# A change to a kernel

A Trainium2 kernel in raw Bass. Each change is traced through the code before it is run; then its result is given, and at the end why.

## The inputs

From the reference program:

~~~python
D_MODEL = 1024
BATCH = 1
SEQ = 1024
DEPTH = 1
N_MEM = 256
EPS = 1e-6
NEG_INF = -1e30
Q_BLOCK = 128
MLA_HEADS = 8
MLA_NOPE = 64
MLA_ROPE = 32
MLA_V = 64
MLA_Q_RANK = 256
MLA_KV_RANK = 128
ROPE_THETA = 10000.0
NSA_HEADS = 8
NSA_KV_GROUPS = 2
NSA_HD = 64
CMP_LEN = 32
CMP_STRIDE = 16
CMP_HIDDEN = 128
SLC_LEN = 64
SLC_TOPK = 16
WIN = 512
FORCE_SCORE = 1e9
REL_BUCKETS = 32
REL_MAX_EXACT = 16
REL_MAX_DIST = 512
MEM_HEADS = 4
MEM_HD = 64
N_EXPERTS = 32
TOP_K = 4
D_FF = 1024
SWIGLU_LIMIT = 7.0
SWIGLU_ALPHA = 1.702
MOE_BLOCK = 128
D_MIX = MLA_HEADS * MLA_V + NSA_HEADS * NSA_HD
IN_SPLIT_SIZES = (MLA_Q_RANK, MLA_KV_RANK, MLA_ROPE, NSA_HEADS * NSA_HD) + (NSA_KV_GROUPS * NSA_HD,) * 6 + (3 * NSA_HEADS,)
IN_COLS = sum(IN_SPLIT_SIZES)
kernel_name = "hymba_mla_nsa_t5bias_memxattn_gptoss_moe"
~~~

The reference program's inputs, by name, type and shape:

~~~text
x: float32 [1, 1024, 1024]
mem: float32 [1, 256, 1024]
g_attn_norm: float32 [1, 1024]
w_in: float32 [1, 1024, 1720]
g_cq: float32 [1, 256]
w_uq: float32 [1, 256, 768]
g_ckv: float32 [1, 128]
w_ukv: float32 [1, 128, 1024]
g_q_mla: float32 [1, 96]
g_k_mla: float32 [1, 96]
cmp_k_pos: float32 [1, 32, 64]
cmp_k_w1: float32 [1, 32, 64, 128]
cmp_k_w2: float32 [1, 128, 64]
cmp_v_pos: float32 [1, 32, 64]
cmp_v_w1: float32 [1, 32, 64, 128]
cmp_v_w2: float32 [1, 128, 64]
g_q_nsa: float32 [1, 64]
g_k_nsa: float32 [1, 64]
rel_table: float32 [32, 8]
g_out_mla: float32 [1, 512]
g_out_nsa: float32 [1, 512]
w_out: float32 [1, 1024, 1024]
g_mem_norm: float32 [1, 1024]
g_mem_src: float32 [1, 1024]
w_mq: float32 [1, 1024, 256]
w_mkv: float32 [1, 1024, 512]
g_mq: float32 [1, 64]
g_mk: float32 [1, 64]
w_mo: float32 [1, 256, 1024]
g_moe_norm: float32 [1, 1024]
router_w: float32 [1, 1024, 32]
router_b: float32 [1, 32]
w_gate_up: float32 [1, 32, 1024, 2048]
b_gate_up: float32 [1, 32, 2048]
w_down: float32 [1, 32, 1024, 1024]
b_down: float32 [1, 32, 1024]
~~~

## The kernel

This version passes the check below. Parts that the changes do not touch are left out, as marked.

~~~python
from contextlib import ExitStack
import numpy as np
import concourse.bass as bass
from concourse import mybir
F32 = mybir.dt.float32
U32 = mybir.dt.uint32
I32 = mybir.dt.int32
ALU = mybir.AluOpType
ACT = mybir.ActivationFunctionType
AX = mybir.AxisListType
P = 128
D = 1024
S = 1024
NT = S // P
KD = D // P
EPS = 1e-6
NEG = -1e30
HM, NOPE, ROPE, VD = 8, 64, 32, 64
QK = NOPE + ROPE
QR, KVR = 256, 128
HN, G, HD = 8, 2, 64
HPG = HN // G
CMP_LEN, CMP_STRIDE, CMP_HID = 32, 16, 128
NCMP = (S - CMP_LEN) // CMP_STRIDE + 1
WIN = 512
BUCKETS, MAX_EXACT, MAX_DIST = 32, 16, 512
N_MEM, MH, MHD = 256, 4, 64
NE, TOPK, FF = 32, 4, 1024
# ... lines 29 to 32 left out
C_KC, C_VC, C_KS, C_VS, C_KW, C_VW, C_GT = 928, 1056, 1184, 1312, 1440, 1568, 1696
REV = S + P
PASS = 256
NPASS = NE + (S * TOPK - NE) // PASS
NOBODY = 1 << 20
CAP = S
CREDIT = 8
# ... lines 40 to 43 left out
    def __init__(self, eng, sem, turn=0, per=0):
        self.eng, self.sem, self.base, self.per, self.n = eng, sem, turn * per, per, 0
# ... lines 46 to 51 left out
def bcast(ap, shape):
    return ap.to_broadcast(shape)
# ... lines 54 to 57 left out
def add_tools(nc, e, ctx):
    e.sb = lambda n, s, d=F32: ctx.enter_context(nc.sbuf_tensor(n, s, d))
    e.sems, e.plain_sems = [], []
    def sem(name):
        e.sems.append(nc.alloc_semaphore(name=name))
        return e.sems[-1]
    def dma_sem(name):
        e.plain_sems.append(nc.alloc_semaphore(name=name))
        return e.plain_sems[-1]
# ... lines 67 to 69 left out
    e.dma_sem = dma_sem
    ctx.callback(clear_all)
# ... lines 72 to 88 stand in the diff
        sp.dma_start(e.gx_m[:, :], e.g_mem_src[0].rearrange("(k p) -> p k", p=P)).then_inc(e.memory_in, 16)
def load_project_weights(nc, e, sp):
    for dst, src in ((e.ident_a[:, :], e.c_ident), (e.w_in_t[:, :, :], e.w_in[0].rearrange("(k p) n -> p k n", p=P)),
# ... lines 92 to 108 stand in the diff
        onehot = sb("onehot", [BUCKETS, REV])
# ... lines 110 to 120 stand in the diff
                give_credit(pool, e.sems)
            @block.sync
            def _(sp):
                sp.dma_start(onehot[:, :], e.c_onehot).then_inc(s_in, 16)
                sp.dma_start(negrow[:, :], e.c_negrow).then_inc(s_in, 16)
                sp.dma_start(negwin[:, :], e.c_negwin).then_inc(s_in, 16)
                sp.dma_start(ident[:, :], e.c_ident).then_inc(s_in, 16)
                sp.dma_start(bgu[:, :], e.b_gate_up[0]).then_inc(s_in, 16)
                sp.wait_ge(s_tab, CREDIT + 1)
# ... lines 130 to 139 stand in the diff
                dve.wait_ge(s_in, CREDIT + 16 * 6)
                for k, neg in enumerate((negrow, negwin)):
                    dve.wait_ge(s_rows, CREDIT + k + 1)
                    dve.tensor_tensor(rev[:, k, :].rearrange("h (c n) -> h c n", c=3), ps[0:HN + 1, 0:3, 0:REV // 3],
                                      neg[:, :].rearrange("h (c n) -> h c n", c=3), ALU.add).then_inc(s_rowsum, 1)
                dve.wait_ge(s_rows, CREDIT + 3)
                dve.tensor_copy(e.bgT[:, :, :].rearrange("p (b j) n -> p b j n", b=4),
                                ps[:, 4:8, 0:4 * NE].rearrange("p b (j n) -> p b j n", n=NE)).then_inc(s_rowsum, 1)
            @block.tensor
            def _(pe):
                pe.wait_ge(s_in, CREDIT + 16 * 6)
                for k in range(2):
                    if k:
                        pe.wait_ge(s_rowsum, CREDIT + 1)
                    for c in range(3):
                        mm = pe.matmul(ps[0:HN + 1, c, 0:REV // 3], table[:, :], onehot[:, c * (REV // 3):(c + 1) * (REV // 3)],
                                       start=True, stop=True)
                    mm.then_inc(s_rows, 1)
                for half in range(2):
                    for j in range(8):
                        n = half * 8 + j
                        mm = pe.transpose(ps[:, 4 + n // 4, (n % 4) * NE:(n % 4 + 1) * NE],
                                          bgu[:, 2 * P * j + half:2 * P * (j + 1):2], ident[0:NE, 0:NE])
                mm.then_inc(s_rows, 1)
def stage_project(nc, e):
    with ExitStack() as ctx:
        sb, sem, ps = add_tools(nc, e, ctx)
        def pair(name, shape):
            return [sb(name + str(b), shape) for b in range(2)]
# ... lines 169 to 176 stand in the diff
        hT = pair("hT_a", [P, KD, P])
        pr = pair("pr", [P, IN_COLS])
        st1 = pair("st1", [P, 14])
        cn = pair("cn", [P, 384])
        cT = pair("cT", [P, 3, P])
        qk = pair("qk", [P, 2 * HM, QK])
# ... lines 183 to 188 left out
        qkT = pair("qkT", [QK, 2 * HM, P])
        nT = pair("nT", [P, 8, P])
        s_ssq, s_std, s_xn, s_xT, s_hT = (sem("a_" + n) for n in ("ssq", "std", "xn", "xT", "hT"))
        s_pr, s_prA, s_prD, s_st1, s_std1, s_cn, s_cT, s_cTd = (sem("a_" + n) for n in ("proj", "projA", "projD", "st1", "std1", "cn", "cT", "cTd"))
# ... lines 193 to 205 stand in the diff
                        pool.dma_start(x[b][:, :], e.x[0, bass.ds((2 * u + b) * P, P), :]).then_inc(s_x, 16)
                    pool.wait_ge(s_qk, CREDIT + 2 * u)
                    hold(pool, e.pool_passed)
                    for b in range(2):
# ... lines 210 to 215 stand in the diff
                        t = 2 * u + b
# ... lines 217 to 238 left out
            def _(act):
# ... lines 240 to 280 left out
            def _(dve):
                dve.memset(eps[:, :], EPS).then_inc(s_eps, 1)
                dve.wait_ge(e.project_in, 16 * N_PROJECT)
                with dve.Fori(0, NT // 2) as u:
# ... lines 285 to 331 left out
                    for b in range(2):
                        t = 2 * u + b
                        dve.wait_ge(s_up, CREDIT + t + 1)
                        kv = ps[:, 4 * b + 2:4 * b + 4, :].rearrange("p c (n d) -> p c n d", d=NOPE + VD)
                        ch(dve.tensor_copy(qk[b][:, HM:, 0:NOPE].rearrange("p (c n) d -> p c n d", c=2), kv[:, :, :, 0:NOPE]))
                        dve.tensor_copy(v_m[b][:, :, :].rearrange("p (c n) d -> p c n d", c=2), kv[:, :, :, NOPE:]).then_inc(s_upD, 1)
# ... lines 338 to 340 left out
                        dve.tensor_reduce(st2[b][:, :], sqk, AX.X, ALU.add).then_inc(s_st2, 1)
                    for b in range(2):
                        t = 2 * u + b
                        dve.wait_ge(s_std2, CREDIT + t + 1)
# ... lines 345 to 351 stand in the diff
                        x1, x2 = qk[b][:, :, NOPE:NOPE + 16], qk[b][:, :, NOPE + 16:]
                        cos, sin = (bcast(trig[b][:, a:a + 16].unsqueeze(1), [P, 16, 16]) for a in (0, 16))
# ... lines 354 to 357 left out
                        dve.tensor_tensor(x2, ra[b][:, 2, :, :], ra[b][:, 3, :, :], ALU.add).then_inc(s_qk, 1)
# ... lines 359 to 365 left out
            def _(pe):
                pe.wait_ge(e.project_in, 16 * N_PROJECT)
                with pe.Fori(0, NT // 2) as u:
# ... lines 369 to 400 left out
                    for b in range(2):
# ... lines 402 to 404 left out
                        for j in range(8):
                            src = nq[b][:, j * P:(j + 1) * P] if j < 6 else pr[b][:, C_KC + (j - 6) * P:C_KC + (j - 5) * P]
# ... lines 407 to 415 left out
def stage_compress(nc, e):
    with ExitStack() as ctx:
        sb, sem, ps = add_tools(nc, e, ctx)
        ident = sb("ident_c", [P, P])
# ... lines 420 to 425 left out
        gk = sb("gk", [P, HD])
        eps = sb("eps_c", [P, 1])
# ... lines 428 to 430 left out
        sq = sb("sq_c", [NCMP, G, HD])
        st = sb("st_c", [NCMP, G])
        kT = sb("kT_c", [HD, G, NCMP])
        s_in, s_ps, s_dv, s_act, s_out = (sem("c_" + n) for n in ("in", "pe", "dve", "act", "stored"))
        with nc.Block() as block:
            @block.gpsimd
            def _(pool):
                give_credit(pool, e.sems)
            @block.sync
            def _(sp):
                sp.dma_start(ident[:, :], e.c_ident).then_inc(s_in, 16)
                sp.dma_start(gk[:, :], e.g_k_nsa[0].partition_broadcast(P)).then_inc(s_in, 16)
                for i in range(2):
                    for g in range(G):
                        sp.dma_start(kcT[:, i, g, :], e.d_cn[i, g * HD:(g + 1) * HD, :]).then_inc(s_in, 16)
                for i, (a, b, c) in enumerate(((e.cmp_k_w1, e.cmp_k_w2, e.cmp_k_pos), (e.cmp_v_w1, e.cmp_v_w2, e.cmp_v_pos))):
                    sp.dma_start(w1[:, i, :, :], a[0].rearrange("l d f -> d l f")).then_inc(s_in, 16)
                    sp.dma_start(w2[:, i, :], b[0]).then_inc(s_in, 16)
                    sp.dma_start(pos[:, i, :], c[0]).then_inc(s_in, 16)
                sp.wait_ge(s_dv, CREDIT + 11)
                sp.dma_start(e.d_ck.rearrange("g d n -> d g n"), kT[:, :, :]).then_inc(s_out, 16)
                sp.dma_start(e.d_cv.rearrange("g n d -> n g d"), cc[:, G:, :]).then_inc(s_out, 16)
                sp.wait_ge(s_out, CREDIT + 32)
# ... lines 454 to 477 left out
            def _(act):
                for i in range(2):
                    act.wait_ge(s_dv, CREDIT + 4 + 2 * i)
                    act.activation(hid[:, i, :], u[:, i, :], ACT.Gelu_apprx_tanh).then_inc(s_act, 1)
                act.wait_ge(s_dv, CREDIT + 9)
                act.activation(st[:, :], st[:, :], ACT.Sqrt, bias=eps[0:NCMP, 0:1], scale=1.0 / HD).then_inc(s_act, 1)
# ... lines 484 to 486 left out
                def step(ins):
                    ins.then_inc(s_dv, 1)
                    n[0] += 1
                    dve.wait_ge(s_dv, CREDIT + n[0])
# ... lines 491 to 510 left out
def stage_attend(nc, e):
# ... lines 512 to 526 left out
    with ExitStack() as ctx:
        sb, sem, ps = add_tools(nc, e, ctx)
        plain = e.dma_sem
        ident = sb("ident_t", [P, P])
# ... lines 531 to 533 left out
        kn = sb("kn", [P, 2, 2, S])
# ... lines 535 to 544 left out
        s_c, s_gate, s_set = plain("t_const"), plain("t_gates"), plain("t_set")
# ... lines 546 to 568 left out
        with nc.Block() as block:
            @block.gpsimd
            def _(pool):
                pool.memset(sc[:, :, :, :], 0.0).then_inc(s_set, 1)
            @block.sync
            def _(sp):
# ... lines 575 to 601 left out
                sp.dma_start(ident[:, :], e.c_ident).then_inc(s_c, 16)
                sp.wait_ge(e.rev_copied, 16)
                sp.dma_start(mstrip[:, :], e.bias_rows(0, HN, 0, S)).then_inc(s_c, 16)
                sp.dma_start(cvalid[:, :], e.c_cvalid).then_inc(s_c, 16)
                load_mla(0)
# ... lines 607 to 612 stand in the diff
                        load_nsa(hp + 2)
# ... lines 614 to 619 left out
            def _(pe):
# ... lines 621 to 727 left out
            def _(dve):
                n = [0]
                def step(ins):
                    ins.then_inc(s_dch, 1)
                    n[0] += 1
                    dve.wait_ge(s_dch, n[0])
# ... lines 734 to 749 left out
                def copies(u, g):
                    for h in range(2):
                        if not by_scalar(h, g) and g < TURNS[u + 1] - TURNS[u]:
                            dst, src = copy_probs(dve, u, h, g)
# ... lines 754 to 792 left out
def stage_memory(nc, e):
    with ExitStack() as ctx:
        sb, sem, ps = add_tools(nc, e, ctx)
# ... lines 796 to 880 stand in the diff
        g_q, rb, iota, ebase = sb("g_q", [P, MHD]), sb("rb", [P, NE]), sb("iota", [P, NE]), sb("ebase", [P, NE])
        eps = sb("eps_x", [P, 1])
        tok = sb("tok", [P, NT, TOPK, 2], U32)
        x, y, h3 = e.x3, sb("y_x", [P, 2, D]), sb("h3_x", [P, 2, D])
# ... lines 885 to 889 left out
        pr, pT = sb("pr_x", [P, MH, N_MEM]), sb("pT_x", [P, 2 * MH, P])
        mx, rs = sb("mx_x", [P, NT, MH]), sb("rs_x", [P, NT, MH])
        o, oT = sb("o_x", [P, MH, MHD]), sb("oT_x", [P, 2, P])
        lg, m8, i8, i8f = sb("lg", [P, NT, NE]), sb("m8", [P, NT, 8]), sb("i8", [P, NT, 8], U32), sb("i8f", [P, NT, 8])
# ... lines 894 to 907 stand in the diff
        with nc.Block() as block:
            @block.sync
            def _(sp):
                def load(k):
                    if k >= 2:
                        sp.wait_ge(m["yT"], C + k - 1)
                    sp.dma_start(y[:, k % 2, :], e.d_y[k * P:(k + 1) * P, :]).then_inc(s_y[k % 2], 16)
                    sp.dma_start(x[:, k % NX, :], e.x[0, k * P:(k + 1) * P, :]).then_inc(s_x[k % NX], 16)
                load(0)
# ... lines 917 to 930 stand in the diff
                                 (ebase[:, :], e.c_ebase.partition_broadcast(P)),
                                 (tok[:, :, :, :], e.c_tok.rearrange("(t p) k o -> p t k o", p=P))):
# ... lines 933 to 939 stand in the diff
                        sp.dma_start(e.d_h3[c * P:(c + 1) * P, :], h3[:, c % 2, :]).then_inc(s_h3st[c % 2], 16)
                for i in range(2):
                    sp.wait_ge(s_h3st[i], C + 16 * (NT // 2))
            @block.gpsimd
            def _(pool):
                give_credit(pool, e.sems)
                pool.memset(e.cnt[:, :], 0.0).then_inc(s_set, 1)
                pool.memset(eps[:, :], EPS).then_inc(s_set, 1)
                pool.wait_ge(s_rest, C + 16 * N_REST)
                for d in range(NT):
                    pool.wait_ge(m["slot"], C + d + 1)
                    for k in range(TOPK):
                        pool.indirect_dma_start(out=e.d_tok, out_offset=bass.IndirectOffsetOnAxis(ap=slot[:, d, k:k + 1], axis=0),
                                                in_=tok[:, d, k, :], in_offset=None).then_inc(s_sc, 16)
                pool.wait_ge(s_sc, 64 * NT)
            @block.scalar
            def _(act):
                n = [0]
                def step(ins):
                    ins.then_inc(s_ak, 1)
                    n[0] += 1
                    act.wait_ge(s_ak, C + n[0])
# ... lines 962 to 968 left out
                for t in range(NT + DEEP - 1):
# ... lines 970 to 982 left out
                    if b is not None:
                        act.wait_ge(m["mx"], C + b + 1)
                        for j in range(MH):
                            act.activation(pr[:, j, :], ps[:, 4 + j % 2, (j // 2) * N_MEM:(j // 2 + 1) * N_MEM], ACT.Exp, bias=mx[:, b, j:j + 1],
                                           accum_out=rs[:, b, j:j + 1]).then_inc(m["p"], 1)
# ... lines 988 to 992 left out
            def _(dve):
                n = [0]
                def step(ins):
                    ins.then_inc(s_dv, 1)
                    n[0] += 1
                    dve.wait_ge(s_dv, C + n[0])
# ... lines 999 to 1002 left out
                def turned(dst, src, gain):
# ... lines 1004 to 1008 left out
                def normed_y(k):
                    wait("ssy", k)
                    step(dve.reciprocal(sy[:, k, :], sy[:, k, :]))
                    dve.tensor_tensor(halves(y[:, k % 2, :]), halves(y[:, k % 2, :]), bcast(sy[:, k, :].unsqueeze(2), [P, 2, 512]), ALU.mult).then_inc(m["yn"], 1)
# ... lines 1013 to 1019 stand in the diff
                    if a is not None:
                        wait("yT", a)
                        turned(yT[:, :, :], ps[:, 0:2, :], g_o[:, :]).then_inc(m["yTd"], 1)
                    if b is not None:
# ... lines 1024 to 1026 left out
                        dve.tensor_reduce(sq4[:, b, :], qsq[:, :, :], AX.X, ALU.add).then_inc(m["qsum"], 1)
# ... lines 1028 to 1039 left out
                        dve.tensor_scalar(gs[:, d, 0:1], m8[:, d, 0:1], -1.0, None, ALU.mult).then_inc(m["gx"], 1)
# ... lines 1041 to 1088 left out
                    if d is not None:
                        wait("bd", d)
                        dve.tensor_tensor(halves(x[:, d % NX, :]), ps[:, 2:4, :], halves(x[:, d % NX, :]), ALU.add).then_inc(m["x3"], 1)
                    if c is not None:
                        wait("mo", c)
                        dve.tensor_tensor(halves(x[:, c % NX, :]), ps[:, 0:2, :], halves(x[:, c % NX, :]), ALU.add).then_inc(m["x2"], 1)
                    if a is not None:
                        wait("h2T", a)
                        turned(h2T[:, :, :], ps[:, 2:4, :], g_m[:, :]).then_inc(m["h2Td"], 1)
# ... lines 1098 to 1103 stand in the diff
                        dve.scalar_tensor_tensor(h3[:, c % 2, :], x[:, c % NX, :], s2[:, c:c + 1], g_e[:, :], ALU.mult, ALU.mult).then_inc(m["h3"], 1)
            @block.tensor
            def _(pe):
                def wait(name, k, per=1):
                    if k is not None and k >= 0:
                        pe.wait_ge(m[name], C + per * (min(k, NT - 1) + 1))
# ... lines 1110 to 1117 left out
                pe.wait_ge(s_first, C + 16 * N_FIRST)
                for t in range(NT + DEEP - 1):
# ... lines 1120 to 1123 left out
                        turn(y[:, a % 2, :], 0).then_inc(m["yT"], 1)
                    if b is not None:
# ... lines 1126 to 1132 stand in the diff
                        wait("p", t - 2, MH)
                        turn(h3[:, d % 2, :], 4).then_inc(m["h3T"], 1)
                    if a is not None:
                        wait("yTd", a)
# ... lines 1137 to 1147 stand in the diff
                        wait("yTd", t)
                        wait("x2", t - 3)
                        for j in range(2 * MH):
                            mm = pe.transpose(ps[:, j // 4, (j % 4) * P:(j % 4 + 1) * P], pr[:, j // 2, (j % 2) * P:(j % 2 + 1) * P], ident[:, :])
# ... lines 1152 to 1189 left out
                            mm = pe.matmul(ps[:, 2 + c2, :], gmT[:, :], bdown[:, c2 * 512:(c2 + 1) * 512], start=True, stop=True)
                        mm.then_inc(m["bd"], 1)
# ... lines 1192 to 1197 stand in the diff
                        wait("h2", a)
                        wait("x3", t - 3)
                        turn(h2[:, :], 2).then_inc(m["h2T"], 1)
def stage_plan(nc, e):
    with ExitStack() as ctx:
        sb, sem, ps = add_tools(nc, e, ctx)
# ... lines 1204 to 1206 left out
        plan = sb("plan_f", [P, 4], I32)
        s_in, s_dv, s_out = sem("p_in"), sem("p_dve"), sem("p_out")
        with nc.Block() as block:
            @block.gpsimd
            def _(pool):
                give_credit(pool, e.sems)
            @block.sync
            def _(sp):
                sp.dma_start(iota[:, :], e.c_iota.partition_broadcast(P)).then_inc(s_in, 16)
                sp.dma_start(pidx[:, :], e.c_pidx).then_inc(s_in, 16)
                sp.wait_ge(s_dv, CREDIT + 25)
                sp.dma_start(e.d_plan.rearrange("(p n) -> p n", n=4), plan[:, :]).then_inc(s_out, 16)
                sp.wait_ge(s_out, CREDIT + 16)
                sp.dma_start(e.plan[:, :], e.d_plan.rearrange("(o n) -> o n", o=1)).then_inc(s_out, 16)
                sp.wait_ge(s_out, CREDIT + 32)
            @block.vector
            def _(dve):
                n = [0]
                def step(ins):
                    ins.then_inc(s_dv, 1)
                    n[0] += 1
                    dve.wait_ge(s_dv, CREDIT + n[0])
# ... lines 1229 to 1252 left out
def stage_experts(nc, e):
    with ExitStack() as ctx:
        sb, sem, ps = add_tools(nc, e, ctx)
        NCH = 4
# ... lines 1257 to 1263 stand in the diff
        gg, ss, uu = (sb(n, [P, 2, PASS]) for n in ("gg", "ss", "uu"))
        aT = sb("aT", [P, JD, PASS])
        ys = sb("ys_e", [P, 2, D])
        s_id, s_src, s_dst, s_xT, s_xTc, s_xset = (sem("e_" + n) for n in
            ("ident", "source_rows", "target_rows", "rowsT", "rowsT_copied", "rows_set"))
        s_x, s_st = e.dma_sem("e_rows"), e.dma_sem("e_stored")
        s_wg = [sem(f"e_wg{c}") for c in range(NCH)]
        s_wd = [sem(f"e_wd{c}") for c in range(NCH)]
# ... lines 1272 to 1274 left out
        s_yr, s_sum, s_free, s_out = [e.dma_sem(f"f_in{b}") for b in range(NCH)], e.dma_sem("f_sum"), e.dma_sem("f_read"), e.dma_sem("f_stored")
# ... lines 1276 to 1299 left out
        with nc.Block() as block:
            @block.sync
            def _(sp):
# ... lines 1303 to 1325 left out
            def _(pool):
# ... lines 1327 to 1442 left out
            def _(pe):
# ... lines 1444 to 1492 left out
def program(nc, e):
    with ExitStack() as ctx:
        keep = lambda n, s, d=F32: ctx.enter_context(nc.sbuf_tensor(n, s, d))
        e.bgT = keep("bgT", [P, 16, NE])
# ... lines 1497 to 1503 stand in the diff
        e.d_qm, e.d_km, e.d_vm = d("d_qm", [HM, QK, S]), d("d_km", [HM, QK, S]), d("d_vm", [HM, S, VD])
        e.d_qn_flat = d("d_qn", [HN, HD, S])
# ... lines 1506 to 1510 left out
        e.d_y, e.d_h3 = d("d_y", [S, D]), d("d_h3", [S, D])
        e.d_tok, e.d_ys, e.d_plan = d("d_tok", [NE * CAP, 2], U32), d("d_ys", [S * TOPK, D]), d("d_plan", [4 * P], I32)
# ... lines 1513 to 1519 stand in the diff
                memory_tiles(nc, e, lambda n, s, d=F32: memory.enter_context(nc.sbuf_tensor(n, s, d)))
                stage_setup(nc, e)
# ... lines 1522 to 1528 stand in the diff
        stage_experts(nc, e)
def shape_constants():
    dist = (S - 1) - np.arange(REV)
# ... lines 1532 to 1567 left out
    e.x, e.mem, e.g_attn_norm, e.w_in, e.g_cq, e.w_uq = (dram[n] for n in 'x mem g_attn_norm w_in g_cq w_uq'.split())
    e.g_ckv, e.w_ukv, e.g_q_mla, e.g_k_mla, e.cmp_k_pos, e.cmp_k_w1 = (dram[n] for n in 'g_ckv w_ukv g_q_mla g_k_mla cmp_k_pos cmp_k_w1'.split())
    e.cmp_k_w2, e.cmp_v_pos, e.cmp_v_w1, e.cmp_v_w2, e.g_q_nsa, e.g_k_nsa = (dram[n] for n in 'cmp_k_w2 cmp_v_pos cmp_v_w1 cmp_v_w2 g_q_nsa g_k_nsa'.split())
    e.rel_table, e.g_out_mla, e.g_out_nsa, e.w_out, e.g_mem_norm, e.g_mem_src = (dram[n] for n in 'rel_table g_out_mla g_out_nsa w_out g_mem_norm g_mem_src'.split())
    e.w_mq, e.w_mkv, e.g_mq, e.g_mk, e.w_mo, e.g_moe_norm = (dram[n] for n in 'w_mq w_mkv g_mq g_mk w_mo g_moe_norm'.split())
    e.router_w, e.router_b, e.w_gate_up, e.b_gate_up, e.w_down, e.b_down = (dram[n] for n in 'router_w router_b w_gate_up b_gate_up w_down b_down'.split())
    e.c_onehot, e.c_negrow, e.c_negwin, e.c_ident, e.c_before = (dram[n] for n in 'c_onehot c_negrow c_negwin c_ident c_before'.split())
    e.c_ones, e.c_trig, e.c_inv_d, e.c_post, e.c_post2, e.c_cvalid = (dram[n] for n in 'c_ones c_trig c_inv_d c_post c_post2 c_cvalid'.split())
# ... lines 1576 to 1580 left out
~~~

## The check

Each version is built for the chip and then run in the instruction-level simulator with its race detector on. The run must end, and the outputs must be finite and agree with the reference within bounds. A version can fail by a data race, a semaphore race, a deadlock, NaN or inf, wrong values, a read of memory that it has not written, or a refusal by the build. The simulator fills memory that was never written with NaN and refuses most reads of bytes that still belong to an earlier tile.

## Change 1, to the kernel above

~~~diff
--- before.py
+++ after.py
@@ -72,17 +72,19 @@
     e.sem = sem
     e.ps = ctx.enter_context(nc.psum_tensor("ps" + str(nc.next_id()), [P, 8, 512], F32))
     return e.sb, e.sem, e.ps
-N_MEMORY, N_PROJECT = 5, 28
+N_MEMORY, N_PROJECT = 5, 14
 def front_tiles(nc, e, keep):
     e.w_in_t, e.w_uq_t, e.w_ukv_t = keep("w_in", [P, KD, IN_COLS]), keep("w_uq", [P, 2, HM * QK]), keep("w_ukv", [P, HM * (NOPE + VD)])
     e.ident_a, e.g_x, e.g_c = keep("ident_a", [P, P]), keep("g_x", [P, KD]), keep("g_c", [P, 3])
-    e.g_qk, e.g_qn, e.g_kn = keep("g_qk", [P, 2 * HM, QK]), keep("g_qn", [P, HD]), keep("g_kn", [P, HD])
+    e.g_qk, e.g_qn, e.g_kn = keep("g_qk", [P, 2, QK]), keep("g_qn", [P, HD]), keep("g_kn", [P, HD])
     e.inv_d, e.post, e.post2 = keep("inv_d", [P, 14]), keep("post", [P, 14]), keep("post2", [P, 16])
+    e.x_t, e.trig_t = [keep("x_a" + str(b), [P, D]) for b in range(2)], [keep("trig" + str(b), [P, ROPE]) for b in range(2)]
+    e.rev = keep("rev", [HN + 1, 2, REV])
 def memory_tiles(nc, e, keep):
     e.ident_m, e.w_mkv_t, e.mem_t = keep("ident_m", [P, P]), keep("w_mkv", [P, KD, 2 * MH * MHD]), keep("m", [P, N_MEM // P, D])
     e.gx_m, e.gk_m = keep("gx_m", [P, KD]), keep("gk_m", [P, MHD])
 def load_memory(nc, e, sp):
-    for dst, src in ((e.ident_m[:, :], e.c_ident), (e.mem_t[:, :, :], e.mem[0].rearrange("(t p) d -> p t d", p=P)),
+    for dst, src in ((e.mem_t[:, :, :], e.mem[0].rearrange("(t p) d -> p t d", p=P)), (e.ident_m[:, :], e.c_ident),
                      (e.w_mkv_t[:, :, :], e.w_mkv[0].rearrange("(k p) n -> p k n", p=P)), (e.gk_m[:, :], e.g_mk[0].partition_broadcast(P))):
         sp.dma_start(dst, src).then_inc(e.memory_in, 16)
     with nc.allow_non_contiguous_dma("gain columns, once"):
@@ -92,17 +94,16 @@
                      (e.w_uq_t[:, :, :], e.w_uq[0].rearrange("(k p) n -> p k n", p=P)), (e.w_ukv_t[:, :], e.w_ukv[0])):
         sp.dma_start(dst, src).then_inc(e.project_in, 16)
 def load_project_gains(nc, e, sp):
-    for dst, src in ((e.inv_d[:, :], e.c_inv_d.partition_broadcast(P)), (e.post[:, :], e.c_post.partition_broadcast(P)),
-                     (e.post2[:, :], e.c_post2.partition_broadcast(P)),
-                     (e.g_qn[:, :], e.g_q_nsa[0].partition_broadcast(P)), (e.g_kn[:, :], e.g_k_nsa[0].partition_broadcast(P))):
-        sp.dma_start(dst, src).then_inc(e.project_in, 16)
-    for i in range(2 * HM):
-        sp.dma_start(e.g_qk[:, i, :], (e.g_q_mla if i < HM else e.g_k_mla)[0].partition_broadcast(P)).then_inc(e.project_in, 16)
     with nc.allow_non_contiguous_dma("gain columns, once"):
         for dst, src in ((e.g_x[:, :], e.g_attn_norm[0].rearrange("(k p) -> p k", p=P)),
                          (e.g_c[:, 0:2], e.g_cq[0].rearrange("(k p) -> p k", p=P)),
                          (e.g_c[:, 2:3], e.g_ckv[0].rearrange("(k p) -> p k", p=P))):
             sp.dma_start(dst, src).then_inc(e.project_in, 16)
+    for dst, src in ((e.inv_d[:, :], e.c_inv_d.partition_broadcast(P)), (e.post[:, :], e.c_post.partition_broadcast(P)),
+                     (e.post2[:, :], e.c_post2.partition_broadcast(P)),
+                     (e.g_qn[:, :], e.g_q_nsa[0].partition_broadcast(P)), (e.g_kn[:, :], e.g_k_nsa[0].partition_broadcast(P)),
+                     (e.g_qk[:, 0, :], e.g_q_mla[0].partition_broadcast(P)), (e.g_qk[:, 1, :], e.g_k_mla[0].partition_broadcast(P))):
+        sp.dma_start(dst, src).then_inc(e.project_in, 16)
 def stage_setup(nc, e):
     with ExitStack() as ctx:
         sb, sem, ps = add_tools(nc, e, ctx)
@@ -110,11 +111,10 @@
         negrow = sb("negrow", [HN + 1, REV])
         negwin = sb("negwin", [HN + 1, REV])
         table = sb("table", [BUCKETS, HN + 1])
-        rev = sb("rev", [HN + 1, 2, REV])
+        rev = e.rev
         bgu = sb("bgu", [NE, 2 * FF])
         ident = sb("ident_s", [P, P])
         s_in, s_tab, s_rows, s_rowsum = sem("u_in"), sem("u_table"), sem("u_rows"), sem("u_row_done")
-        s_out = sem("u_rev_stored")
         with nc.Block() as block:
             @block.gpsimd
             def _(pool):
@@ -130,10 +130,10 @@
                 sp.dma_start(table[:, 0:HN], e.rel_table).then_inc(s_in, 16)
                 load_memory(nc, e, sp)
                 load_project_weights(nc, e, sp)
-                sp.wait_ge(s_rowsum, CREDIT + 2)
-                sp.dma_start(e.d_rev.rearrange("k h n -> h k n"), rev[:, :, :]).then_inc(s_out, 16)
-                load_project_gains(nc, e, sp)
-                sp.wait_ge(s_out, CREDIT + 16)
+            @block.scalar
+            def _(act):
+                act.wait_ge(s_rowsum, CREDIT + 2)
+                act.dma_start(e.d_rev.rearrange("k h n -> h k n"), rev[:, :, :]).then_inc(e.rev_stored, 16)
             @block.vector
             def _(dve):
                 dve.memset(table[:, :], 0.0).then_inc(s_tab, 1)
@@ -169,8 +169,7 @@
         w_in, w_uq, w_ukv, ident = e.w_in_t, e.w_uq_t, e.w_ukv_t, e.ident_a
         g_x, g_c, g_qk, g_qn, g_kn, inv_d, post, post2 = e.g_x, e.g_c, e.g_qk, e.g_qn, e.g_kn, e.inv_d, e.post, e.post2
         eps = sb("eps_a", [P, 1])
-        x = pair("x_a", [P, D])
-        trig = pair("trig", [P, ROPE])
+        x, trig = e.x_t, e.trig_t
         sq = sb("sq_a", [P, IN_COLS])
         st = pair("st_a", [P, 4])
         xn = pair("xn_a", [P, D])
@@ -193,13 +192,13 @@
         s_up, s_upA, s_upD, s_st2, s_std2, s_nq, s_qk, s_gt = (sem("a_" + n) for n in ("up", "upA", "upD", "st2", "std2", "nq", "qk", "gates"))
         s_oT, s_oTA, s_oTD, s_st, s_dch, s_ach = (sem("a_" + n) for n in ("outT", "outTA", "outTD", "stored", "dve_chain", "act_chain"))
         s_qkg, s_ra, s_ro, s_eps = sem("a_qkg"), sem("a_ra"), sem("a_ro"), sem("a_eps")
-        s_x, s_trig = e.dma_sem("a_x"), e.dma_sem("a_trig")
+        s_x, s_trig = e.x_in, e.trig_in
         DVE_A = 17
         with nc.Block() as block:
             @block.gpsimd
             def _(pool):
                 give_credit(pool, e.sems)
-                with pool.Fori(0, NT // 2) as u:
+                with pool.Fori(1, NT // 2) as u:
                     pool.wait_ge(s_xn, CREDIT + 2 * u)
                     hold(pool, e.pool_passed)
                     for b in range(2):
@@ -210,6 +209,7 @@
                         pool.dma_start(trig[b][:, :], e.c_trig[bass.ds((2 * u + b) * P, P), :]).then_inc(s_trig, 16)
             @block.sync
             def _(sp):
+                sp.wait_ge(e.rev_stored, 16)
                 sp.dma_start(e.d_bias.rearrange("h p n -> p h n"), bass.AP(e.d_rev.tensor, 0, [[0, P], [REV, 2 * (HN + 1)], [1, REV]])).then_inc(e.rev_copied, 16)
                 with sp.Fori(0, NT // 2) as u:
                     for b in range(2):
@@ -345,7 +345,8 @@
                         ch(dve.reciprocal(st2[b][:, :], st2[b][:, :]))
                         ch(dve.tensor_tensor(st2[b][:, :], st2[b][:, :], post2[:, :], ALU.mult))
                         ch(dve.tensor_tensor(qk[b][:, :, :], qk[b][:, :, :], bcast(st2[b][:, :].unsqueeze(2), [P, 16, QK]), ALU.mult))
-                        dve.tensor_tensor(qk[b][:, :, :], qk[b][:, :, :], g_qk[:, :, :], ALU.mult).then_inc(s_qkg, 1)
+                        qk4 = qk[b][:, :, :].rearrange("p (w h) d -> p w h d", w=2)
+                        dve.tensor_tensor(qk4, qk4, bcast(g_qk[:, :, :].unsqueeze(2), [P, 2, HM, QK]), ALU.mult).then_inc(s_qkg, 1)
                         dve.wait_ge(s_qkg, CREDIT + t + 1)
                         dve.wait_ge(s_trig, 32 * u + 32)
                         hold(dve, e.dve_passed)
@@ -607,6 +608,7 @@
                 load_nsa(0)
                 load_mla(1)
                 load_nsa(1)
+                sp.dma_start(e.w_rows[:, :, :], e.w_out[0].rearrange("(k p) n -> p k n", p=P)).then_inc(e.w_out_in, 16)
                 for hp in range(PAIRS):
                     if hp + 2 < PAIRS:
                         load_mla(hp + 2)
@@ -796,85 +798,94 @@
         MT = N_MEM // P
         ident, w, gx, gk, m = e.ident_m, e.w_mkv_t, e.gx_m, e.gk_m, e.mem_t
         eps = sb("eps_m", [P, 1])
-        mn, sq = sb("mn", [P, D]), sb("sq_m", [P, D])
-        st, sk = sb("st_m", [P, 2]), sb("sk_m", [P, MH])
-        mT = sb("mT", [P, KD, P])
-        kk = sb("kk", [P, MH, MHD])
+        mn, sq, mT = ([sb(n + str(i), s) for i in range(MT)] for n, s in (("mn", [P, D]), ("sq_m", [P, D]), ("mT", [P, KD, P])))
+        st, sk, kk = ([sb(n + str(i), s) for i in range(MT)] for n, s in (("st_m", [P, 3]), ("sk_m", [P, 2 * MH]), ("kk", [P, MH, MHD])))
         none = sb("none", [P, 2 * NE * CAP // P], U32)
-        s_pe, s_act, s_dv, s_z, s_k = (sem("m_" + n) for n in ("pe", "act", "dve", "rows_unused", "key"))
+        s_none, s_reset, s_eps, s_ssq, s_std, s_rstd, s_mn = (sem("m_" + n) for n in ("none", "rows_unused", "eps", "ssq", "std", "rstd", "mn"))
+        s_mTp, s_mT, s_kv, s_kk, s_kkT, s_kTm = (sem("m_" + n) for n in ("turned", "mT", "kv", "kk", "kk_turned", "kTm"))
+        s_k2, s_ssk, s_sdk, s_rsk, s_kn, s_vmem = (sem("m_" + n) for n in ("k2", "ssk", "sdk", "rsk", "kn", "vmem"))
         with nc.Block() as block:
             @block.sync
             def _(sp):
-                sp.wait_ge(s_z, CREDIT + 1)
-                sp.dma_start(e.d_tok.rearrange("(p n) o -> p (n o)", p=P), none[:, :]).then_inc(s_z, 16)
-                sp.wait_ge(s_z, CREDIT + 17)
+                sp.wait_ge(s_none, CREDIT + 1)
+                sp.dma_start(e.d_tok.rearrange("(p n) o -> p (n o)", p=P), none[:, :]).then_inc(s_reset, 16)
+                load_project_gains(nc, e, sp)
+                sp.wait_ge(s_reset, CREDIT + 16)
             @block.gpsimd
             def _(pool):
                 give_credit(pool, e.sems)
-                pool.memset(none[:, :], NOBODY).then_inc(s_z, 1)
+                pool.memset(none[:, :], NOBODY).then_inc(s_none, 1)
+                for b in range(2):
+                    pool.dma_start(e.x_t[b][:, :], e.x[0, b * P:(b + 1) * P, :]).then_inc(e.x_in, 16)
+                for b in range(2):
+                    pool.dma_start(e.trig_t[b][:, :], e.c_trig[b * P:(b + 1) * P, :]).then_inc(e.trig_in, 16)
             @block.scalar
             def _(act):
+                act.wait_ge(s_eps, CREDIT + 1)
                 act.wait_ge(e.memory_in, 16 * N_MEMORY)
                 for i in range(MT):
-                    act.wait_ge(s_dv, CREDIT + 7 * i + 1)
-                    act.activation(sq[:, :], m[:, i, :], ACT.Square, accum_out=st[:, 0:1]).then_inc(s_act, 1)
-                    act.wait_ge(s_act, CREDIT + 3 * i + 1)
-                    act.activation(st[:, 1:2], st[:, 0:1], ACT.Sqrt, bias=eps[:, 0:1], scale=1.0 / D).then_inc(s_act, 1)
-                    act.wait_ge(s_dv, CREDIT + 7 * i + 5)
-                    act.activation(sk[:, :], sk[:, :], ACT.Sqrt, bias=eps[:, 0:1], scale=1.0 / MHD).then_inc(s_act, 1)
+                    act.activation(sq[i][:, :], m[:, i, :], ACT.Square, accum_out=st[i][:, 0:1]).then_inc(s_ssq, 1)
+                for i in range(MT):
+                    act.wait_ge(s_ssq, CREDIT + i + 1)
+                    act.activation(st[i][:, 1:2], st[i][:, 0:1], ACT.Sqrt, bias=eps[:, 0:1], scale=1.0 / D).then_inc(s_std, 1)
+                for i in range(MT):
+                    act.wait_ge(s_ssk, CREDIT + i + 1)
+                    act.activation(sk[i][:, MH:], sk[i][:, 0:MH], ACT.Sqrt, bias=eps[:, 0:1], scale=1.0 / MHD).then_inc(s_sdk, 1)
             @block.vector
             def _(dve):
-                n = [0]
-                def step(ins):
-                    ins.then_inc(s_dv, 1)
-                    n[0] += 1
-                    dve.wait_ge(s_dv, CREDIT + n[0])
-                step(dve.memset(eps[:, :], EPS))
+                dve.memset(eps[:, :], EPS).then_inc(s_eps, 1)
                 dve.wait_ge(e.memory_in, 16 * N_MEMORY)
                 for i in range(MT):
-                    dve.wait_ge(s_act, CREDIT + 3 * i + 2)
-                    dve.reciprocal(st[:, 1:2], st[:, 1:2]).then_inc(s_k, 1)
-                    dve.wait_ge(s_k, CREDIT + 4 * i + 1)
-                    step(dve.tensor_scalar(mn[:, :], m[:, i, :], st[:, 1:2], None, ALU.mult))
-                    dve.wait_ge(s_pe, CREDIT + 3 * i + 1)
-                    step(dve.tensor_tensor(mT[:, :, :].rearrange("p (c n) d -> p c n d", c=2), ps[:, 0:2, :].rearrange("p c (n d) -> p c n d", d=P),
-                                           bcast(gx[:, :].rearrange("p (c n) -> p c n", c=2).unsqueeze(3), [P, 2, 4, P]), ALU.mult))
-                    dve.wait_ge(s_pe, CREDIT + 3 * i + 2)
-                    dve.tensor_copy(kk[:, :, :], ps[:, 2, 0:256].rearrange("p (h d) -> p h d", d=MHD)).then_inc(s_k, 1)
-                    dve.wait_ge(s_k, CREDIT + 4 * i + 2)
-                    step(dve.tensor_tensor(sq[:, 0:256].rearrange("p (h d) -> p h d", d=MHD), kk[:, :, :], kk[:, :, :], ALU.mult))
-                    step(dve.tensor_reduce(sk[:, :], sq[:, 0:256].rearrange("p (h d) -> p h d", d=MHD), AX.X, ALU.add))
-                    dve.wait_ge(s_act, CREDIT + 3 * i + 3)
-                    dve.reciprocal(sk[:, :], sk[:, :]).then_inc(s_k, 1)
-                    dve.wait_ge(s_k, CREDIT + 4 * i + 3)
-                    dve.tensor_tensor(kk[:, :, :], kk[:, :, :], bcast(sk[:, :].unsqueeze(2), [P, MH, MHD]), ALU.mult).then_inc(s_k, 1)
-                    dve.wait_ge(s_k, CREDIT + 4 * i + 4)
-                    step(dve.tensor_tensor(kk[:, :, :], kk[:, :, :], bcast(gk[:, :].unsqueeze(1), [P, MH, MHD]), ALU.mult))
-                    step(dve.tensor_copy(e.vmem[:, i, :, :], ps[:, 2, 256:512].rearrange("p (h d) -> p h d", d=MHD)))
-                    dve.wait_ge(s_pe, CREDIT + 3 * i + 3)
-                    step(dve.tensor_copy(e.kTm[:, :, i * P:(i + 1) * P], ps[:, 3, 0:256].rearrange("p (j n) -> p j n", n=P)))
+                    dve.wait_ge(s_std, CREDIT + i + 1)
+                    dve.reciprocal(st[i][:, 2:3], st[i][:, 1:2]).then_inc(s_rstd, 1)
+                    dve.wait_ge(s_rstd, CREDIT + i + 1)
+                    dve.tensor_scalar(mn[i][:, :], m[:, i, :], st[i][:, 2:3], None, ALU.mult).then_inc(s_mn, 1)
+                for i in range(MT):
+                    dve.wait_ge(s_mTp, CREDIT + i + 1)
+                    dve.tensor_tensor(mT[i][:, :, :].rearrange("p (c n) d -> p c n d", c=2), ps[:, 4 * i:4 * i + 2, :].rearrange("p c (n d) -> p c n d", d=P),
+                                      bcast(gx[:, :].rearrange("p (c n) -> p c n", c=2).unsqueeze(3), [P, 2, 4, P]), ALU.mult).then_inc(s_mT, 1)
+                for i in range(MT):
+                    dve.wait_ge(s_kv, CREDIT + i + 1)
+                    dve.tensor_copy(kk[i][:, :, :], ps[:, 4 * i + 2, 0:256].rearrange("p (h d) -> p h d", d=MHD)).then_inc(s_k2, 1)
+                    dve.wait_ge(s_k2, CREDIT + 2 * i + 1)
+                    dve.tensor_tensor(sq[i][:, 0:256].rearrange("p (h d) -> p h d", d=MHD), kk[i][:, :, :], kk[i][:, :, :], ALU.mult).then_inc(s_k2, 1)
+                    dve.wait_ge(s_k2, CREDIT + 2 * i + 2)
+                    dve.tensor_reduce(sk[i][:, 0:MH], sq[i][:, 0:256].rearrange("p (h d) -> p h d", d=MHD), AX.X, ALU.add).then_inc(s_ssk, 1)
+                    dve.wait_ge(s_sdk, CREDIT + i + 1)
+                    dve.reciprocal(sk[i][:, 0:MH], sk[i][:, MH:]).then_inc(s_rsk, 1)
+                    dve.wait_ge(s_rsk, CREDIT + i + 1)
+                    dve.tensor_tensor(kk[i][:, :, :], kk[i][:, :, :], bcast(sk[i][:, 0:MH].unsqueeze(2), [P, MH, MHD]), ALU.mult).then_inc(s_kn, 1)
+                    dve.wait_ge(s_kn, CREDIT + i + 1)
+                    dve.tensor_tensor(kk[i][:, :, :], kk[i][:, :, :], bcast(gk[:, :].unsqueeze(1), [P, MH, MHD]), ALU.mult).then_inc(s_kk, 1)
+                for i in range(MT):
+                    dve.tensor_copy(e.vmem[:, i, :, :], ps[:, 4 * i + 2, 256:512].rearrange("p (h d) -> p h d", d=MHD)).then_inc(s_vmem, 1)
+                for i in range(MT):
+                    dve.wait_ge(s_kkT, CREDIT + i + 1)
+                    dve.tensor_copy(e.kTm[:, :, i * P:(i + 1) * P], ps[:, 4 * i + 3, 0:256].rearrange("p (j n) -> p j n", n=P)).then_inc(s_kTm, 1)
             @block.tensor
             def _(pe):
                 pe.wait_ge(e.memory_in, 16 * N_MEMORY)
                 for i in range(MT):
-                    pe.wait_ge(s_dv, CREDIT + 7 * i + 2)
+                    pe.wait_ge(s_mn, CREDIT + i + 1)
                     for k in range(KD):
-                        mm = pe.transpose(ps[:, k // 4, (k % 4) * P:(k % 4 + 1) * P], mn[:, k * P:(k + 1) * P], ident[:, :])
-                    mm.then_inc(s_pe, 1)
-                    pe.wait_ge(s_dv, CREDIT + 7 * i + 3)
+                        mm = pe.transpose(ps[:, 4 * i + k // 4, (k % 4) * P:(k % 4 + 1) * P], mn[i][:, k * P:(k + 1) * P], ident[:, :])
+                    mm.then_inc(s_mTp, 1)
+                for i in range(MT):
+                    pe.wait_ge(s_mT, CREDIT + i + 1)
                     for k in range(KD):
-                        mm = pe.matmul(ps[:, 2, :], mT[:, k, :], w[:, k, :], start=(k == 0), stop=(k == KD - 1))
-                    mm.then_inc(s_pe, 1)
-                    pe.wait_ge(s_dv, CREDIT + 7 * i + 6)
+                        mm = pe.matmul(ps[:, 4 * i + 2, :], mT[i][:, k, :], w[:, k, :], start=(k == 0), stop=(k == KD - 1))
+                    mm.then_inc(s_kv, 1)
+                for i in range(MT):
+                    pe.wait_ge(s_kk, CREDIT + i + 1)
                     for j in range(2):
-                        mm = pe.transpose(ps[:, 3, j * P:(j + 1) * P], kk[:, 2 * j:2 * j + 2, :].rearrange("p h d -> p (h d)"), ident[:, :])
-                    mm.then_inc(s_pe, 1)
+                        mm = pe.transpose(ps[:, 4 * i + 3, j * P:(j + 1) * P], kk[i][:, 2 * j:2 * j + 2, :].rearrange("p h d -> p (h d)"), ident[:, :])
+                    mm.then_inc(s_kkT, 1)
 def stage_mix(nc, e):
     with ExitStack() as ctx:
         sb, sem, ps = add_tools(nc, e, ctx)
         NX = NT
         ident, before, ones = sb("ident_x", [P, P]), sb("before", [P, P]), sb("ones", [P, P])
-        w_out, w_mq = sb("w_out", [P, KD, D]), sb("w_mq", [P, KD, MH * MHD])
+        w_out, w_mq = e.w_rows, sb("w_mq", [P, KD, MH * MHD])
         w_mo, rw = sb("w_mo", [P, 2, D]), sb("rw", [P, KD, NE])
         bdown = sb("bdown", [NE, D])
         g_o, g_m, g_e = sb("g_o", [P, KD]), sb("g_m", [P, KD]), sb("g_e", [P, D])
@@ -894,14 +905,14 @@
         g4, gs, hot, tmp = e.g4, sb("gs", [P, NT, 2]), sb("hot", [P, TOPK, NE]), sb("tmp", [P, TOPK, NE])
         mask, gm, gmT, where = sb("mask", [P, NE]), sb("gm", [P, NE]), sb("gmT", [NE, P]), sb("where", [P, NE])
         slf, slot = sb("slf", [P, NT, TOPK]), sb("slot", [P, NT, TOPK], U32)
-        s_first, s_wout, s_rest, s_set = sem("x_first"), sem("x_wout"), sem("x_rest"), sem("x_set")
+        s_first, s_wmq, s_wmo, s_rest, s_set = sem("x_first"), sem("x_wmq"), sem("x_wmo"), sem("x_rest"), sem("x_set")
         s_y, s_x = [sem(f"x_y{i}") for i in range(2)], [sem(f"x_x{i}") for i in range(NX)]
         s_h3st = [sem(f"x_h3_stored{i}") for i in range(2)]
         s_sc, s_dv, s_ak = e.dma_sem("x_scattered"), sem("x_dve"), sem("x_act")
         m = {n: sem("x_m_" + n) for n in ("yn yT yTd o1 x1 h2 h2T h2Td q qsum qd qT qTd s mx p pT pTc O on oT oTd mo x2 h3 h3T h3Td lg gx g4 "
                                           "msk rk gmT slot bd x3 ssy ss1 qn ss2").split()}
         C = CREDIT
-        N_FIRST, N_REST = 2, 14
+        N_FIRST, N_REST = 5, 9
         DEEP = 4
         def tiles_of(t):
             return [k if 0 <= k < NT else None for k in (t, t - 1, t - 2, t - 3)]
@@ -917,14 +928,14 @@
                 sp.dma_start(ident[:, :], e.c_ident).then_inc(s_first, 16)
                 with nc.allow_non_contiguous_dma("gain columns, once"):
                     for dst, src in ((g_o[:, 0:4], e.g_out_mla[0].rearrange("(k p) -> p k", p=P)),
-                                     (g_o[:, 4:8], e.g_out_nsa[0].rearrange("(k p) -> p k", p=P))):
-                        sp.dma_start(dst, src).then_inc(s_rest, 16)
-                    sp.dma_start(g_m[:, :], e.g_mem_norm[0].rearrange("(k p) -> p k", p=P)).then_inc(s_first, 16)
-                sp.dma_start(w_out[:, :, :], e.w_out[0].rearrange("(k p) n -> p k n", p=P)).then_inc(s_wout, 16)
-                for dst, src in ((w_mq[:, :, :], e.w_mq[0].rearrange("(k p) n -> p k n", p=P)),
-                                 (g_q[:, :], e.g_mq[0].partition_broadcast(P)),
-                                 (w_mo[:, :, :], e.w_mo[0].rearrange("(k p) n -> p k n", p=P)),
-                                 (g_e[:, :], e.g_moe_norm[0].partition_broadcast(P)),
+                                     (g_o[:, 4:8], e.g_out_nsa[0].rearrange("(k p) -> p k", p=P)),
+                                     (g_m[:, :], e.g_mem_norm[0].rearrange("(k p) -> p k", p=P))):
+                        sp.dma_start(dst, src).then_inc(s_first, 16)
+                sp.dma_start(g_q[:, :], e.g_mq[0].partition_broadcast(P)).then_inc(s_first, 16)
+                sp.dma_start(w_mq[:, :, :], e.w_mq[0].rearrange("(k p) n -> p k n", p=P)).then_inc(s_wmq, 16)
+                load(1)
+                sp.dma_start(w_mo[:, :, :], e.w_mo[0].rearrange("(k p) n -> p k n", p=P)).then_inc(s_wmo, 16)
+                for dst, src in ((g_e[:, :], e.g_moe_norm[0].partition_broadcast(P)),
                                  (rw[:, :, :], e.router_w[0].rearrange("(k p) n -> p k n", p=P)), (bdown[:, :], e.b_down[0]),
                                  (before[:, :], e.c_before), (ones[:, :], e.c_ones),
                                  (rb[:, :], e.router_b[0].partition_broadcast(P)), (iota[:, :], e.c_iota.partition_broadcast(P)),
@@ -933,7 +944,7 @@
                     sp.dma_start(dst, src).then_inc(s_rest, 16)
                 for t in range(NT + DEEP - 1):
                     a, b, c, d = tiles_of(t)
-                    if t + 1 < NT:
+                    if 1 <= t < NT - 1:
                         load(t + 1)
                     if c is not None:
                         sp.wait_ge(m["h3"], C + c + 1)
@@ -1013,7 +1024,6 @@
                 dve.wait_ge(s_set, C + 2)
                 normed_y(0)
                 dve.wait_ge(s_first, C + 16 * N_FIRST)
-                dve.wait_ge(s_rest, C + 16 * N_REST)
                 step(dve.tensor_scalar(g_q[:, :], g_q[:, :], MHD ** -0.5, None, ALU.mult))
                 for t in range(NT + DEEP - 1):
                     a, b, c, d = tiles_of(t)
@@ -1098,6 +1108,8 @@
                     if c is not None:
                         wait("ss2", c)
                         step(dve.reciprocal(s2[:, c:c + 1], s2[:, c:c + 1]))
+                        if c == 0:
+                            dve.wait_ge(s_rest, C + 16 * N_REST)
                         if c >= 2:
                             dve.wait_ge(s_h3st[c % 2], C + 16 * (c // 2))
                             wait("h3T", c - 2)
@@ -1126,7 +1138,7 @@
                         wait("h2Td", b)
                         wait("oTd", t - 3)
                         if b == 0:
-                            pe.wait_ge(s_rest, C + 16 * N_REST)
+                            pe.wait_ge(s_wmq, C + 16)
                         project(h2T, w_mq, slice(0, MH * MHD), 6).then_inc(m["q"], 1)
                     if d is not None:
                         wait("h3", d)
@@ -1137,11 +1149,13 @@
                         wait("h2Td", t - 1)
                         wait("x3", t - 4)
                         if a == 0:
-                            pe.wait_ge(s_wout, C + 16)
+                            pe.wait_ge(e.w_out_in, 16)
                         project(yT, w_out, slice(0, 512), 2)
                     if d is not None:
                         wait("h3Td", d)
                         wait("gmT", d - 1)
+                        if d == 0:
+                            pe.wait_ge(s_rest, C + 16 * N_REST)
                         project(h3T, rw, slice(0, NE), 7).then_inc(m["lg"], 1)
                     if c is not None:
                         wait("p", c, MH)
@@ -1192,6 +1206,8 @@
                     if c is not None:
                         wait("oTd", c)
                         wait("pTc", c)
+                        if c == 0:
+                            pe.wait_ge(s_wmo, C + 16)
                         project(oT, w_mo, slice(0, 512), 0, n=2)
                         project(oT, w_mo, slice(512, 1024), 1, n=2).then_inc(m["mo"], 1)
                     if a is not None:
@@ -1257,7 +1273,7 @@
         JD = FF // P
         ident = sb("ident_e", [P, P])
         wg = sb("wg", [P, NCH, KD, 512])
-        wd = sb("wd", [P, NCH, 2, D])
+        wd = e.w_rows[:, :, :].rearrange("p (c k) n -> p c k n", k=2)
         src, dst = sb("src", [P, 2, 2], U32), sb("dst", [P, 2, 2], U32)
         xg, xT = sb("xg", [P, 2, D]), sb("xT_e", [P, KD, PASS])
         bias = sb("bias", [P, 16])
@@ -1497,7 +1513,6 @@
         e.kTm = keep("kTm", [P, 2, N_MEM])
         e.vmem = keep("vmem", [P, N_MEM // P, MH, MHD])
         e.cnt = keep("cnt", [P, NE])
-        e.plan = keep("plan", [1, 4 * P], I32)
         e.pe_passed = e.act_passed = e.dve_passed = e.pool_passed = e.sp_passed = ctx.enter_context(nc.semaphore("passed"))
         d = lambda n, s, t=F32: nc.dram_tensor(n, s, t, kind="Internal").ap()
         e.d_rev = d("d_rev", [2, HN + 1, REV])
@@ -1513,7 +1528,8 @@
         e.d_bias = d("d_bias", [2 * (HN + 1), P, REV])
         e.rev_copied = ctx.enter_context(nc.semaphore("rev_copied"))
         e.bias_rows = lambda k, h, c0, w: bass.AP(e.d_bias.tensor, (k * (HN + 1) + h) * P * REV + c0 + P - 1, [[REV - 1, P], [1, w]])
-        e.memory_in, e.project_in = ctx.enter_context(nc.semaphore("memory_in")), ctx.enter_context(nc.semaphore("project_in"))
+        e.memory_in, e.project_in, e.rev_stored, e.x_in, e.trig_in = (ctx.enter_context(nc.semaphore(n)) for n in
+                                                                      ("memory_in", "project_in", "rev_stored", "x_in", "trig_in"))
         with ExitStack() as front:
             front_tiles(nc, e, lambda n, s, d=F32: front.enter_context(nc.sbuf_tensor(n, s, d)))
             with ExitStack() as memory:
@@ -1522,7 +1538,9 @@
                 stage_memory(nc, e)
             stage_project(nc, e)
         stage_compress(nc, e)
+        e.w_rows, e.w_out_in = keep("w_rows", [P, KD, D]), ctx.enter_context(nc.semaphore("w_out_in"))
         stage_attend(nc, e)
+        e.plan = keep("plan", [1, 4 * P], I32)
         e.x3, e.g4 = keep("x3", [P, NT, D]), keep("g4", [P, NT, TOPK])
         stage_mix(nc, e)
         stage_plan(nc, e)
~~~

### Trace

1. Hunks in order.
 - N_PROJECT 28 to 14. `g_qk` shrinks to [P,2,QK]. `x_t`, `trig_t` and `rev` become front tiles. `load_memory` swaps two DMAs.
 - `load_project_gains` is reordered, with 2 `g_qk` loads in place of 16.
 - Setup: `rev = e.rev`; the store to `d_rev` moves from SP to ACT on `e.rev_stored`; SP's waits and the gains call go.
 - Project: x/trig use the front tiles and `e.x_in`/`e.trig_in`; Pool's loop starts at 1; SP waits `rev_stored`; the `g_qk` multiply gets a 4-dim view.
 - Attend: SP loads `e.w_rows` on `e.w_out_in`.
 - Memory stage: rewritten in phases, tiles per i, PSUM banks 4i..4i+3, 19 semaphores; Pool loads x and trig; SP loads the gains.
 - Mix: `w_out` is `e.w_rows`; `s_wmq`, `s_wmo`; N_FIRST 5, N_REST 9; `load(1)` early; waits moved.
 - Experts: `wd` is a view of `w_rows`.
 - Program: `plan` kept later, five named semaphores, `w_rows` kept before attend.

2. Counts on `project_in`. Weights: ident_a, w_in, w_uq, w_ukv = 4. Gains: g_x, two g_c = 3; inv_d, post, post2, g_qn, g_kn, two g_qk = 7. 4+3+7 = 14. The old sum was 4+5+16+3 = 28. `memory_in`: mem, ident, w_mkv, gk, gx_m = 5. Both match.

3. Does anyone read `d_rev` before it is stored? ACT waits `s_rowsum, CREDIT + 2`, which DVE reaches after its k=1 add, so both halves of `rev` are written. The DMA adds 16 to `rev_stored`, and project's SP executes `sp.wait_ge(e.rev_stored, 16)` before the `d_bias` copy. Can `rev`'s bytes be reused during the store? They belong to `front`, which closes after project, and that wait lies inside project. The third increment of `s_rowsum` was unwaited before as well; beyond Pool's credit, ACT's wait at `CREDIT + 2` is met by ordered DVE increments only.

4. Gains now load in the memory stage, on SP after the `d_tok` reset is issued. Their first printed readers are in project behind `wait_ge(e.project_in, 16 * N_PROJECT)`, which needs all 14 DMAs.

5. x and trig. Memory-stage Pool issues x rows 0..127 and 128..255 (+32 on `x_in`), then trig (+32). Project trip u=0 finds tiles 0 and 1. Pool's first trip is u=1: `wait_ge(s_xn, CREDIT + 2)` means both tiles of trip 0 were read into xn; then rows 256.. and 384... u=3 loads rows 768 and 896 after CREDIT+6. DVE's `wait_ge(s_trig, 32 * u + 32)` sees 32, 64, 96, 128. Trig reuse at u=1 waits `s_qk` CREDIT+2, after both rotations. Does skipping one `hold` on Pool matter? Its body is left out, and no printed line waits on `passed`.

6. The `g_qk` multiply. `qk` is [P,16,96], split to [P,2,8,96]; rows 0..7 are queries, 8..15 keys, and `HM:` is where the key copies go. The gain is [P,2,1,96] broadcast over 8, so w=0 is g_q_mla and w=1 is g_k_mla: the old values. Are three free dims legal? The `mT` multiply, in the old version too, is written with operands [P,2,4,P] with a broadcast on the same `tensor_tensor`, so the form is likely one the builder accepts. Input and output overlap exactly, and the preceding op is wrapped in `ch(`.

7. Memory stage, ACT and DVE head. ACT waits `s_eps` 9, then `memory_in` 80. Square i=0,1 give `s_ssq` 9, 10; Sqrt reads st column 0 after waiting 9, then 10, and writes column 1. DVE waits `s_std` 9, writes column 2, waits `s_rstd` 9, scales mn0, `s_mn` 9; the same for i=1 with 10. Each same-engine dependency has its wait, as the Trainium skill's Vector page demands by denying that the drain makes a read-after-write safe.

8. PE and banks. i=0 transposes fill banks 0,1; i=1 fills 4,5. DVE reads 0,1 after `s_mTp` 9 while PE may write 4,5. Matmuls go to bank 2, then 6, after `s_mT` 9, 10. Key transposes go to 3 and 7. DVE reads bank 2 after `s_kv` 9 while PE writes 6; the vmem copies of banks 2 and 6 come after DVE waited `s_kv` 9 and 10, and PE is then on 3 and 7. No bank is shared in time. The PSUM page's collision rule is by bank and quadrant, so nothing collides. Each kv group opens with `start=(k == 0)` in its own bank.

9. The key chain. `s_k2` waits are 9, 10 for i=0 and 11, 12 for i=1, against two increments a trip. DVE writes `sq[i]` over ACT's Square output: DVE waited `s_std`, which ACT raised after waiting `s_ssq`, so the write is ordered. sk columns 0:4 are read by ACT's Sqrt after `s_ssk`, and overwritten by DVE after `s_sdk`. `kk` goes through `s_rsk`, `s_kn`, `s_kk`, and PE waits `s_kk`.
 Deadlock? For i=0 DVE needs only ACT's std of sk, ACT needs only `s_ssk`, and PE's kv matmuls need `s_mT`, both raised earlier in DVE's order. No cycle.

10. The old DVE waited on its last copies; the new `s_vmem`, `s_kTm` have no waiter. Are vmem and kTm safe for mix, and the clears safe? The end of Block must order this. Setup's `bgT` copy likewise ended on an unwaited increment before the same clear. Several stages also separate these writes from mix.

11. `w_rows`, [P,8,1024] = 32 KiB, is kept after `front` closes and before attend, so it overlaps no live tile. SP writes it in attend; PE waits `e.w_out_in, 16` at a == 0 before the first `project(yT, w_out`. Experts' view is [P,4,2,D], equal to the old wd; its reloads follow the mix and plan stages.
 Space: mix and experts swap one 32 KiB tile for another. Attend gains 32 KiB less plan's 2 KiB, and its tiles are mostly left out, so the total cannot be formed. Project gains rev 9216 − g_qk 5376 − plan 2048 = 1792 bytes.

12. Mix counts. First: ident, two g_o, g_m, g_q = 5. Rest: g_e, rw, bdown, before, ones, rb, iota, ebase, tok = 9. DVE's removed `s_rest` wait covered g_o and g_q, now under `s_first`. g_e is first read at c=0 behind the new wait; rb, iota, ebase belong to d=0 at t=3, after DVE's c=0 wait at t=2. PE: w_mq waits at b=0, w_mo at c=0, rw at d=0 before `project(h3T, rw`, with bdown later. Pool still waits `s_rest` before reading tok.

13. SP loads: load(0), load(1) with no wait, then t=1..6 load 2..7; eight tiles, none twice. load(2) waits `yT` C+1 after all weight DMAs are issued, so DVE's `s_rest` wait cannot block on it.

14. No fault was followed to failure. The riskiest new access is DVE's overwrite and PE's bank use in the phased memory stage, closed by `dve.wait_ge(s_std, ...)` and the 4i bank offset. The remaining doubts are attend's space and the hidden `hold`. The forecast is a pass.

Verdict before the run: it passes the check (chance of passing: 80 in 100).

### Result

The version passed the check. It also gave the right result on a Trainium2 chip.

## Why change 1 passed

A near version failed with a data race:

~~~text
PsumBankConflict: PSUM bank conflict (core 0): Activation READ(ps146) and the earlier DVE READ(ps146) both use PSUM bank 2, partitions 0-31, and nothing orders them: the earlier instruction is DVE instruction #12 and engine Activation is only synchronized with DVE instructions through #10.
Prior Instruction I-221 : DVE TensorCopy wait:S[m_kv]>=9 out=[dt.float32@kk0_set:[[256, 128], [1, 256]]] in=[dt.float32@ps146_set+1024:[[4096, 128], [1, 256]]]  update:S[m_k2]++1
Current Instruction I-197 : ACT Activation wait:S[m_kv]>=9 out=[dt.float32@vmem_set:[[512, 128], [1, 256]]] in=[dt.float32@ps146_set+1280:[[4096, 128], [1, 256]], 0, 1, 0] func=ActivationFunctionType.Copy 
~~~

From that version to this one (the hunks that bear on the fault; 4 others are left out):

~~~diff
--- before.py
+++ after.py
@@ -830,6 +830,4 @@
                     act.activation(st[i][:, 1:2], st[i][:, 0:1], ACT.Sqrt, bias=eps[:, 0:1], scale=1.0 / D).then_inc(s_std, 1)
                 for i in range(MT):
-                    act.wait_ge(s_kv, CREDIT + i + 1)
-                    act.activation(e.vmem[:, i, :, :], ps[:, 4 * i + 2, 256:512].rearrange("p (h d) -> p h d", d=MHD), ACT.Copy)
                     act.wait_ge(s_ssk, CREDIT + i + 1)
                     act.activation(sk[i][:, MH:], sk[i][:, 0:MH], ACT.Sqrt, bias=eps[:, 0:1], scale=1.0 / MHD).then_inc(s_sdk, 1)
@@ -860,4 +858,6 @@
                     dve.wait_ge(s_kn, CREDIT + i + 1)
                     dve.tensor_tensor(kk[i][:, :, :], kk[i][:, :, :], bcast(gk[:, :].unsqueeze(1), [P, MH, MHD]), ALU.mult).then_inc(s_kk, 1)
+                for i in range(MT):
+                    dve.tensor_copy(e.vmem[:, i, :, :], ps[:, 4 * i + 2, 256:512].rearrange("p (h d) -> p h d", d=MHD)).then_inc(s_vmem, 1)
                 for i in range(MT):
                     dve.wait_ge(s_kkT, CREDIT + i + 1)
~~~

The easiest place to break is PSUM bank `4 * i + 2`, where one matmul group leaves keys in columns 0 to 255 and values in 256 to 511, each copied out separately. Here both copies are issued by DVE: the key copy into `kk[i]`, then, after the whole key loop, `dve.tensor_copy(e.vmem[:, i, :, :], ps[:, 4 * i + 2, 256:512]...)`. One engine issues both, so no two engines read that bank, and DVE has already waited `s_kv` at 9 and 10. In the printed block ACT touches no PSUM.

The near version had ACT copy the values after `act.wait_ge(s_kv, CREDIT + i + 1)`. Its message names the pair: DVE I-221 reading `ps146_set+1024` and ACT I-197 reading `ps146_set+1280`, both behind `m_kv>=9`. Offset 1024 is 2 × 512, the start of bank 2; 1280 is its column 256. The shared wait releases both at once, ACT is synchronized with DVE only through #10, and the earlier read is #12.

The rule comes from the message and agrees with the Trainium skill's PSUM page: two engines in one bank and quadrant collide, reads against reads included, even on disjoint columns. PE stays clear: it has finished that bank's group when `s_kv` rises and moves on to other banks.

The trace in hindsight. The forecast was right. Step 8 decided it: it placed the vmem copies on DVE behind `s_kv` 9 and 10 and kept PE in other banks. It weighed PE against DVE only and did not say that ACT reads no PSUM, the point that the near version breaks.

Step 5, "skipping one `hold` on Pool": the skipped trip holds two printed calls, one after the `s_xn` wait and one after the `s_qk` wait. Step 9, "DVE needs only ACT's std of sk": in that loop it also waits `s_kv` from PE, besides its own `s_k2`, `s_rsk` and `s_kn`.

Steps 5 (`hold`), 6 (`ch`), 10 (the clear), 11 (attend's space) and 12 (part of mix) rested on left-out lines. The pass settles that attend fits and that the skipped trip did no damage.

To carry over. When a rewrite splits the evacuation of one PSUM bank into two copies that share a quadrant, check that both copies are on one engine or ordered, as by a semaphore: a common wait on the producing matmul orders neither against the other, even for reads of disjoint columns.
